# A change to a kernel

A Trainium2 kernel in Tile. Each change is traced through the code before it is run; then its result is given, and at the end why.

## The inputs

From the reference program:

~~~python
D_MODEL = 1024
BATCH = 1
SEQ = 512
DEPTH = 1
D_MIX = D_MODEL
GDN_HEADS = 4
GDN_HEAD_DIM = 128
GDN_WIDTH = GDN_HEADS * GDN_HEAD_DIM
CONV_WIDTH = 5
CHUNK = 64
SWA_HEADS = 8
SWA_HEAD_DIM = 64
SWA_WIDTH = SWA_HEADS * SWA_HEAD_DIM
DILATION_PATTERNS = ((128, 1), (512, 4), (2048, 16))
BAND_BLOCK = 64
REL_BUCKETS = 32
REL_MAX_DISTANCE = 1024
D_FF = 2816
EPS = 1e-6
NEG_BIG = -1e30
SPLITS = (3 * GDN_WIDTH, GDN_WIDTH, 2 * GDN_HEADS, 2 * GDN_HEADS, 3 * SWA_WIDTH)
N_IN = sum(SPLITS)
kernel_name = "hybrid_gdn_dilated_swa_macaron"
_drawn_inputs = setup_inputs
def setup_inputs(seed: int = 0) -> dict:
    key = jax.random.key(seed)
    ks = jax.random.split(key, 24)
    f32 = jnp.float32
    def dense(k, shape, fan_in):
        return jax.random.normal(k, shape, f32) * (fan_in ** -0.5)
    def gain(k, shape):
        return 1.0 + 0.02 * jax.random.normal(k, shape, f32)
    x = jax.random.normal(ks[0], (BATCH, SEQ, D_MODEL), f32)
    ffn1_norm = gain(ks[1], (DEPTH, D_MODEL))
    ffn1_w_gate = dense(ks[2], (DEPTH, D_MODEL, D_FF), D_MODEL)
    ffn1_w_up = dense(ks[3], (DEPTH, D_MODEL, D_FF), D_MODEL)
    ffn1_w_down = dense(ks[4], (DEPTH, D_FF, D_MODEL), D_FF)
    mix_norm = gain(ks[5], (DEPTH, D_MODEL))
    w_in = dense(ks[6], (DEPTH, D_MODEL, N_IN), D_MODEL)
    conv_w = dense(ks[7], (DEPTH, 3 * GDN_WIDTH, CONV_WIDTH), CONV_WIDTH)
    a_log = jnp.log(jax.random.uniform(ks[8], (DEPTH, 2, GDN_HEADS), f32, 1.0, 16.0))
    dt = jnp.exp(jax.random.uniform(ks[9], (DEPTH, 2, GDN_HEADS), f32, math.log(1e-3), math.log(1e-1)))
    dt_bias = dt + jnp.log(-jnp.expm1(-dt))
    gdn_norm_w = gain(ks[10], (DEPTH, GDN_HEAD_DIM))
    q_norm_w = gain(ks[11], (DEPTH, SWA_HEAD_DIM))
    k_norm_w = gain(ks[12], (DEPTH, SWA_HEAD_DIM))
    rel_bias = 0.2 * jax.random.normal(ks[13], (REL_BUCKETS, SWA_HEADS), f32)
    w_out = dense(ks[14], (DEPTH, D_MIX, D_MODEL), D_MIX)
    ffn2_norm = gain(ks[15], (DEPTH, D_MODEL))
    ffn2_w_gate = dense(ks[16], (DEPTH, D_MODEL, D_FF), D_MODEL)
    ffn2_w_up = dense(ks[17], (DEPTH, D_MODEL, D_FF), D_MODEL)
    ffn2_w_down = dense(ks[18], (DEPTH, D_FF, D_MODEL), D_FF)
    final_norm = gain(ks[19], (DEPTH, D_MODEL))
    return {"x": x, "ffn1_norm": ffn1_norm, "ffn1_w_gate": ffn1_w_gate, "ffn1_w_up": ffn1_w_up,
            "ffn1_w_down": ffn1_w_down, "mix_norm": mix_norm, "w_in": w_in, "conv_w": conv_w,
            "a_log": a_log, "dt_bias": dt_bias, "gdn_norm_w": gdn_norm_w, "q_norm_w": q_norm_w,
            "k_norm_w": k_norm_w, "rel_bias": rel_bias, "w_out": w_out, "ffn2_norm": ffn2_norm,
            "ffn2_w_gate": ffn2_w_gate, "ffn2_w_up": ffn2_w_up, "ffn2_w_down": ffn2_w_down,
            "final_norm": final_norm}
def setup_inputs(seed=0):
    import zlib
    import numpy as np
    out = dict(_drawn_inputs(seed))
    spreads = {}
    factors = {'ffn1_norm': 5.608,
     'mix_norm': 4.291,
     'gdn_norm_w': 6.895,
     'q_norm_w': 8.0,
     'k_norm_w': 8.0,
     'rel_bias': 11.54,
     'ffn2_norm': 7.77,
     'final_norm': 8.043}
    for name, (base, spread) in spreads.items():
        noise = np.random.default_rng([zlib.crc32(name.encode()), seed]).standard_normal(out[name].shape)
        drawn = base * np.exp(spread * noise) if base else spread * noise
        out[name] = jnp.asarray(drawn.astype(out[name].dtype))
    for name, factor in factors.items():
        out[name] = (out[name] * factor).astype(out[name].dtype)
    return out
~~~

## The kernel

This version passes the check below. Parts that the changes do not touch are left out, as marked.

~~~python
import math
from contextlib import ExitStack
import numpy as np
import concourse.bass as bass
import concourse.tile as tile
from concourse import mybir
from concourse._compat import with_exitstack
F32 = mybir.dt.float32
F32R = mybir.dt.float32r
AF = mybir.ActivationFunctionType
ALU = mybir.AluOpType
AX = mybir.AxisListType
P = 128
T = 512
NKT = 8
NF = 22
NH = 4
NC = 4
SB = 32
EPS = 1e-6
NEG = -1e30
C_F1, C_MIX, C_F2, C_FIN = 0, 8, 16, 24
C_CONV = 32
C_GDN, C_QN, C_KN = 92, 93, 94
C_ALOG, C_DT = 95, 103
# ... lines 26 to 32 stand in the diff
    def _call(self, f, *a, **k):
        if self.fixed and self.last is not None:
            with self.tc.issue_after(self.last.ins):
                self.last = f(*a, **k)
        else:
            self.last = f(*a, **k)
        return self.last
    def matmul(self, *a, **k):
        return self._call(self.te.matmul, *a, **k)
    def transpose(self, *a, **k):
        return self._call(self.te.transpose, *a, **k)
def interleave(streams):
    due = {i: 0.0 for i in range(len(streams))}
    need, events, t = {}, {}, 0.0
    while due:
# ... lines 48 to 56 left out
        y = next(streams[i], None)
        if y is None:
            del due[i]
        elif y[0] == "set":
            events[y[1]] = t + y[2]
        elif y[0] == "need":
# ... lines 63 to 67 left out
def encoder_layer(ctx, tc, xT, gu1, dn1, win, wab, wo1, wo2, gu2, dn2, cols, relb, masks, onehot, lnc, sel, out):
    nc = tc.nc
    te, ve, se, gp, sy = PEQueue(tc, nc.tensor), nc.vector, nc.scalar, nc.gpsimd, nc.sync
    const = ctx.enter_context(tc.tile_pool(name="const", bufs=1))
    xp_ = ctx.enter_context(tc.tile_pool(name="xp", bufs=1))
    wp = ctx.enter_context(tc.tile_pool(name="wp", bufs=2))
    WF = {"pool": None}
    tp = ctx.enter_context(tc.tile_pool(name="tp", bufs=2))
    ps = ctx.enter_context(tc.tile_pool(name="ps", bufs=2, space=bass.MemoryType.PSUM))
    dr = ctx.enter_context(tc.tile_pool(name="dr", bufs=1, space=bass.MemoryType.DRAM))
    def pmm(name):
        return ps.tile([P, T], F32, tag="mm", name=name, bufs=2)
# ... lines 80 to 97 stand in the diff
        return xp_.tile([P, T], dt, tag=tag, name=name or tag)
    x = [slot(f"x{k}") for k in range(NKT)]
    xh, xl = [None] * NKT, [None] * NKT
    R = const.tile([P, T], F32, name="R")
    col = const.tile([P, N_COLS], F32, name="col")
    wqk = const.tile([P, 2], F32, name="wqk")
    mk = const.tile([P, N_MASK], F32, name="mk")
    ones = const.tile([P, P], F32, name="ones")
    eps = const.tile([P, 1], F32, name="eps")
    sy.dma_start(out=x[0], in_=xT[0])
    gp.dma_start(out=col, in_=cols)
    gp.memset(ones, 1.0)
    gp.memset(eps, EPS)
    ve.tensor_scalar(out=wqk[:, 0:1], in0=col[:, C_QN:C_QN + 1], scalar1=-0.0625, scalar2=None, op0=ALU.mult)
    ve.tensor_scalar(out=wqk[:, 1:2], in0=col[:, C_KN:C_KN + 1], scalar1=-0.5, scalar2=None, op0=ALU.mult)
    LE = "natural_log_exp_and_others"
    act = {"silu": [], "pre": None, "nm": 0}
    def silu(o, i):
        act["silu"].append(se.activation(o, i, AF.Silu))
    def preload():
        with ExitStack() as es:
            for i in act["silu"][-8:]:
                es.enter_context(tc.issue_after(i.ins))
            act["pre"] = se.preload_act_table_set(LE)
        act["silu"] = []
    def lx(*a, **k):
        with tc.issue_after(act["pre"].ins):
            return se.activation(*a, **k)
    cnt = [0]
    def wload(src, n, k, big=False, parts=1, then=None):
# ... lines 128 to 132 left out
        raw = pool.tile([P, sz], F32, tag=tg + "raw", name="wraw", bufs=br)
        hi = pool.tile([P, sz], F32R, tag=tg + "hi", name="whi", bufs=bs)
        lo = pool.tile([P, sz], F32R, tag=tg + "lo", name="wlo", bufs=bs)
        sv = src.rearrange("p a b -> p (a b)")
        cnt[0] += 1
        eng = ve if big and (cnt[0] % 2 or cnt[0] == 2) else gp
        for i in range(parts):
            s = slice(i * w // parts, (i + 1) * w // parts)
# ... lines 141 to 148 left out
            se.copy(hi[:, s], raw[:, s])
# ... lines 150 to 155 left out
        ve.tensor_tensor(out=o, in0=a, in1=b.bitcast(F32), op=ALU.subtract)
    def split(hi, lo, src):
        se.copy(hi, src)
        sub(lo, src, hi)
    def mm3(o, wh, wl, rh, rl, start, stop):
        te.matmul(o, lhsT=wh, rhs=rh, start=start, stop=False)
        te.matmul(o, lhsT=wh, rhs=rl, start=False, stop=False)
        act["mm"] = te.matmul(o, lhsT=wl, rhs=rh, start=False, stop=stop)
    def rsq(o, src, n, tag="sq"):
# ... lines 165 to 167 left out
        lx(o, src, AF.Ln, bias=eps, scale=1.0 / n)
        lx(o, o, AF.Exp, scale=-0.5)
        se.activation(a, o, AF.Square, scale=1.0 / math.sqrt(n))
        ve.scalar_tensor_tensor(out=a, in0=src, scalar=n * EPS, in1=a, op0=ALU.add, op1=ALU.mult)
        ve.scalar_tensor_tensor(out=o, in0=a, scalar=-3.0, in1=o, op0=ALU.add, op1=ALU.mult)
    class Norm:
        def __init__(self, ccol):
            self.acc = tmp("ssq", "ssq", bufs=1)
            self.c = ccol
        def add(self, k, do_split=True):
            self.sq(k)
            if do_split:
                self.split(k)
        def sq(self, k):
            if k == 0:
                se.activation(self.acc, x[0], AF.Square)
            else:
                sq = tmp("sq", "sq")
                se.activation(sq, x[k], AF.Square)
                gp.tensor_tensor(out=self.acc, in0=self.acc, in1=sq, op=ALU.add)
        def split(self, k):
            w = col[:, self.c + k:self.c + k + 1]
            xh[k], xl[k] = slot(f"xh{k}", dt=F32R), slot(f"xl{k}", dt=F32R)
            self.last = se.mul(xh[k], x[k], w)
# ... lines 192 to 198 stand in the diff
            ve.tensor_scalar(out=R, in0=R, scalar1=-0.5, scalar2=None, op0=ALU.mult)
    def ffn(gu, dn, norm, nxt, then=None, late=False):
        with tc.tile_pool(name="wf", bufs=2, reuse_waits="tile") as wf, \
                tc.tile_pool(name="hp", bufs=1, reuse_waits="tile") as hp:
            WF["pool"] = wf
            hh = [hp.tile([P, T], F32R, name=f"hh{f}") for f in range(NF)]
            hl = [hp.tile([P, T], F32R, name=f"hl{f}") for f in range(NF)]
            for f in range(NF):
                pg, pu = palt("pg"), palt("pu")
                for j, pt in ((0, pg), (1, pu)):
                    if f == 0 and late:
                        for u in (0, 4):
                            wh, wl = wload(gu[f, j, :, u:u + 4], 4, P)
                            for k in range(u, u + 4):
                                mm3(pt, wh[:, k - u], wl[:, k - u], xh[k], xl[k], k == 0, k == NKT - 1)
                        continue
                    first = then if f == 0 and j == 0 else None
                    wh, wl = wload(gu[f, j], NKT, P, True, 2 if first else 1, first)
                    for k in range(NKT):
                        mm3(pt, wh[:, k], wl[:, k], xh[k], xl[k], k == 0, k == NKT - 1)
                if f == 0:
                    if then is not None or late:
                        with tc.issue_after(norm.last.ins):
                            for k in range(NKT):
                                norm.sq(k)
# ... lines 224 to 230 left out
            for d in range(NKT):
                pd = palt("pd")
                for f0, n in ((0, 8), (8, 8), (16, 6)):
                    wh, wl = wload(dn[d, :, f0:f0 + n], n, P, True)
                    for i in range(n):
                        f = f0 + i
                        mm3(pd, wh[:, i], wl[:, i], hh[f], hl[f], f == 0, f == NF - 1)
                ve.scalar_tensor_tensor(out=x[d], in0=pd, scalar=0.5, in1=x[d], op0=ALU.mult, op1=ALU.add)
# ... lines 239 to 245 left out
    ident = mk[:, M_ID:M_ID + P]
# ... lines 247 to 255 left out
    with ExitStack() as mctx:
        mp = mctx.enter_context(tc.tile_pool(name="mp", bufs=1, reuse_waits="tile"))
        def mt(shape, name, tag=None, dt=F32, bufs=1):
            return mp.tile(shape, dt, name=name, tag=tag or name, bufs=bufs)
# ... lines 260 to 267 left out
        def run(g):
            for _ in g:
                pass
        te.fixed = True
        def bias():
            rb = mt([32, 8], "rb")
            gp.dma_start(out=rb, in_=relb)
            for i in range(2):
# ... lines 276 to 280 left out
                pv = pat("pv")
# ... lines 282 to 295 left out
        qT = mt([P, NH, T], "qT")
        kT = mt([P, NH, T], "kT")
        ktok = mt([P, NH, NC, P], "ktok")
        vtok = mt([P, NH, NC, P], "vtok")
        M = [mt([P, NH * NC, P], f"M{d}") for d in range(2)]
        def conv(j, dst):
            pt = pmm("pc")
            yield from proj(pt, j)
# ... lines 304 to 306 left out
            ve.tensor_tensor(out=xp[:, 2:T + 2], in0=pt, in1=R, op=ALU.mult)
            cw = C_CONV + j * 5
            se.mul(dst, xp[:, 0:T], col[:, cw:cw + 1])
            for t in range(1, 5):
                ve.scalar_tensor_tensor(out=dst, in0=xp[:, t:t + T], scalar=col[:, cw + t:cw + t + 1], in1=dst,
                                        op0=ALU.mult, op1=ALU.add)
        def to_tok(srcT, dst):
            pt = pat("ptr")
            for c in range(NC):
                te.transpose(out=pt[:, c * P:(c + 1) * P], in_=srcT[:, c * P:(c + 1) * P], identity=ident)
            se.copy(dst.rearrange("p c d -> p (c d)"), pt)
        sm = mctx.enter_context(tc.tile_pool(name="sm", bufs=1, reuse_waits="tile"))
        def smt(n):
            return sm.tile([P, 32], F32, name=n)
        def v8(t):
            return t.rearrange("p (c h) -> p c h", c=NC)
        def dhc(t):
            return t.rearrange("p (d h c) -> p d h c", d=2, h=NH)
        vb = {}
        def proj_v(pr):
            pt = pfl("pvb")
            yield from proj(pt, 24 + pr)
            u = tmp("g", "vbT")
            ve.tensor_tensor(out=u, in0=pt, in1=R, op=ALU.mult)
            yield 0.0, 1.5
            ptv = pat("ptv")
            for c in range(NC):
                te.transpose(out=ptv[:, c * P:(c + 1) * P], in_=u[:, c * P:(c + 1) * P], identity=ident)
            for hh in range(2):
                t = slot(f"x{2 * pr + hh}", "vb", F32R).rearrange("p (j e) -> p j e", j=4)
                src = ptv.rearrange("p (j e) -> p j e", j=4)[:, :, hh * 64:(hh + 1) * 64]
                se.copy(t[:, :, 0:64], src)
                sub(t[:, :, 64:128], src, t[:, :, 0:64])
                vb[2 * pr + hh] = t
            yield 0.43, 0.0
        k0 = conv(4, kT[:, 0])
        for _ in range(4):
            next(k0)
        n2.rstd()
        run(k0)
        run(conv(0, qT[:, 0]))
        v0 = proj_v(0)
        for _ in range(4):
# ... lines 350 to 356 stand in the diff
        ve.tensor_copy(abT, pabT[:, 0:64])
        abv = abT.rearrange("p (c s h) -> p c s h", c=NC, s=2)
        av, bv = abv[:, :, 0, :], abv[:, :, 1, :]
        gt = mt([P, T], "gt", tag="ql")
        a_t, ax, y, s_, s2, acc, bx, by = (gt[:, 32 * i:32 * i + 32] for i in range(8))
        g0 = s2
        beta = smt("beta")
        ea = sm.tile([P, 8], F32, name="ea")
        lx(ea, col[:, C_ALOG:C_ALOG + 8], AF.Exp)
        ve.tensor_tensor(out=v8(a_t), in0=av, in1=col[:, C_DT:C_DT + 8].unsqueeze(1).broadcast_to([P, NC, 8]), op=ALU.add)
        ve.scalar_tensor_tensor(out=ax, in0=a_t, scalar=-1.0, in1=a_t, op0=ALU.mult, op1=ALU.max)
        lx(y, ax, AF.Exp, scale=-1.0)
        ve.tensor_scalar(out=s_, in0=y, scalar1=2.0, scalar2=None, op0=ALU.add)
        ve.reciprocal(s_, s_)
        ve.tensor_tensor(out=s_, in0=s_, in1=y, op=ALU.mult)
        ve.tensor_tensor(out=s2, in0=s_, in1=s_, op=ALU.mult)
        ve.tensor_scalar(out=acc, in0=s2, scalar1=2.0 / 19.0, scalar2=2.0 / 17.0, op0=ALU.mult, op1=ALU.add)
        for n in (15, 13, 11, 9, 7, 5, 3, 1):
            ve.tensor_tensor(out=acc, in0=acc, in1=s2, op=ALU.mult)
            ve.tensor_scalar(out=acc, in0=acc, scalar1=2.0 / n, scalar2=None, op0=ALU.add)
        ve.tensor_tensor(out=acc, in0=acc, in1=s_, op=ALU.mult)
        ve.scalar_tensor_tensor(out=acc, in0=a_t, scalar=0.0, in1=acc, op0=ALU.max, op1=ALU.add)
        ve.scalar_tensor_tensor(out=v8(g0), in0=v8(acc), scalar=-1.0,
                                in1=ea.unsqueeze(1).broadcast_to([P, NC, 8]), op0=ALU.mult, op1=ALU.mult)
        ve.scalar_tensor_tensor(out=v8(bx), in0=bv, scalar=-1.0, in1=bv, op0=ALU.mult, op1=ALU.max)
        lx(by, bx, AF.Exp, scale=-1.0)
        ve.tensor_scalar(out=v8(bx), in0=bv, scalar1=0.0, scalar2=None, op0=ALU.min)
        lx(bx, bx, AF.Exp)
        ve.tensor_scalar(out=by, in0=by, scalar1=1.0, scalar2=None, op0=ALU.add)
        ve.reciprocal(by, by)
        ve.tensor_tensor(out=bx, in0=bx, in1=by, op=ALU.mult)
        g = smt("g")
        for d in range(2):
            for src, dst in ((g0, g), (bx, beta)):
                ve.tensor_copy(dhc(dst)[:, d], v8(src)[:, :, d * NH:(d + 1) * NH].rearrange("p c h -> p h c"))
        run(conv(5, kT[:, 1]))
        run(v0)
        bias()
# ... lines 395 to 401 stand in the diff
                          start=True, stop=True)
        cs = sm.tile([P, 96], F32, name="cs")
        act["dexp"] = lx(cs, pcs[:, 0:96], AF.Exp)
        neg_eg, c1, bdec = smt("neg_eg"), smt("c1"), smt("bdec")
        ve.tensor_scalar(out=neg_eg, in0=cs[:, 0:32], scalar1=-1.0, scalar2=None, op0=ALU.mult)
        def sc(t, d, h, c, base=0):
            i = base + d * 16 + h * 4 + c
            return t[:, i:i + 1]
        def decay(h):
            for d in range(2):
                gb = mt([P, T], "gb", tag="L", bufs=3)
                for c in range(NC):
                    if d:
                        se.mul(gb[:, c * P:(c + 1) * P], INC[d], sc(g, d, h, c))
# ... lines 416 to 422 stand in the diff
            with tc.issue_after(act["dexp"].ins):
                silu(t, t)
        zs_d = dr.tile([NH, P, T], F32, name="zs_d")
        def proj_z(h):
            pt = pfl("pz")
            yield from proj(pt, 12 + h)
            z = tmp("g", "z")
            ve.tensor_tensor(out=z, in0=pt, in1=R, op=ALU.mult)
            silu1(z)
            sy.dma_start(out=zs_d[h], in_=z)
        int_d = dr.tile([NC, P, 8, P], F32, name="int_d")
        D1 = dr.tile([2, 16, 4, SB * SB], F32, name="D1")
        ZA = dr.tile([2, 16, 4, SB * SB], F32, name="ZA")
        ZB = dr.tile([2, 16, 4, SB * SB], F32, name="ZB")
        wk = sm.tile([P, 16], F32, name="wk")
        wq = sm.tile([P, 16], F32, name="wq")
        n2k = sm.tile([P, 16], F32, name="n2k")
        def gram_in(h):
            sqs = []
            for t in (kT, qT):
                silu1(t[:, h])
                sq = tmp("sq", "sq2")
                se.activation(sq, t[:, h], AF.Square)
                sqs.append(sq)
# ... lines 447 to 463 stand in the diff
            for c in range(NC):
                s = slice(c * P, (c + 1) * P)
                te.matmul(pkq[:, s], lhsT=kT[:, h, s], rhs=qT[:, h, s], start=True, stop=True)
            for d in range(2):
                decv = M[d][:, h * NC:(h + 1) * NC, :]
                itr = tmp("u", "itr").rearrange("p (c i) -> p c i", c=NC)
                itv = itr if d == 0 else itr[:, ::-1, :]
                ve.tensor_tensor(out=itv, in0=pkq.rearrange("p (c i) -> p c i", c=NC),
                                 in1=INC[d].unsqueeze(1).broadcast_to([P, NC, P]), op=ALU.mult)
                gp.tensor_tensor(out=itv, in0=itv, in1=decv, op=ALU.mult)
                sy.dma_start(out=int_d[:, :, d * NH + h, :].rearrange("s p i -> p s i"), in_=itr)
                for c in range(NC):
                    ve.scalar_tensor_tensor(out=decv[:, c, :], in0=pkk[:, c * P:(c + 1) * P],
                                            scalar=sc(c1, d, h, c), in1=decv[:, c, :], op0=ALU.mult, op1=ALU.mult)
        decay(0)
        decay(1)
        run(conv(6, kT[:, 2]))
        decay(2)
        decay(3)
        sqs = gram_in(0)
        run(conv(2, qT[:, 2]))
        gram(0, sqs)
        sqs = gram_in(1)
        run(conv(7, kT[:, 3]))
        gram(1, sqs)
        sqs = gram_in(2)
        run(conv(3, qT[:, 3]))
        gram(2, sqs)
        v1 = proj_v(1)
        for _ in range(4):
            next(v1)
        sqs = gram_in(3)
        gram(3, sqs)
        run(v1)
        for d in range(2):
            for b in range(4):
                s = slice(b * SB, (b + 1) * SB)
                sy.dma_start(out=D1[d, :, b, :].rearrange("m (r c) -> r m c", r=SB), in_=M[d][s, :, s])
        for d in range(2):
            for p2 in range(2):
                l0, h0 = p2 * 64, p2 * 64 + SB
                r0, c0 = (h0, l0) if d == 0 else (l0, h0)
                gp.memset(M[d][r0:r0 + SB, :, c0:c0 + SB], 0.0)
            r0, c0 = (64, 0) if d == 0 else (0, 64)
            gp.memset(M[d][r0:r0 + 64, :, c0:c0 + 64], 0.0)
        ivn, hlf, t16 = sm.tile([P, 16], F32, name="ivn"), sm.tile([P, 16], F32, name="hlf"), sm.tile([P, 16], F32, name="t16")
        gp.memset(hlf, 0.5)
        gp.tensor_tensor(out=ivn, in0=wk, in1=hlf, op=ALU.pow)
        ve.reciprocal(t16, ivn)
        ve.tensor_tensor(out=t16, in0=t16, in1=wk, op=ALU.mult)
        ve.tensor_tensor(out=ivn, in0=ivn, in1=t16, op=ALU.add)
        pend = {}
        def proj_pair_qk(pr):
            ts = pend[pr] = []
            for isq in (True, False):
                pt = pmm("pqk")
# ... lines 520 to 522 left out
                sq = tmp("sq", "sq4")
                se.activation(sq, t, AF.Square)
                ts.append((isq, t, sq))
        def proj_pair_n(pr):
# ... lines 527 to 529 left out
            for isq, t, sq in ts:
# ... lines 531 to 534 left out
                rs = tmp("g", "rsb")
                rsq(rs, pn, 64.0)
                n = mt([P, T], "qn" if isq else "kn")
                ve.scalar_tensor_tensor(out=n[:, ::-1] if isq else n, in0=t,
                                        scalar=wqk[:, 0:1] if isq else wqk[:, 1:2], in1=rs, op0=ALU.mult, op1=ALU.mult)
                qkn[isq] = n
            yield ("set", f"norm{pr}", 6.0)
        qkn = {}
        def split_pair():
            qn, kn = qkn[True], qkn[False]
            QA = [mt([P, T], f"QA{i}", dt=F32R) for i in range(2)]
            KA = [mt([P, T], f"KA{i}", dt=F32R) for i in range(2)]
            ql = mt([P, T], "ql", dt=F32R)
            for i in range(2):
                me = slice(64 * i, 64 * i + 64)
                ot = slice(64 - 64 * i, 128 - 64 * i)
                se.copy(QA[i][me, :], qn[me, :])
                se.copy(KA[i][me, :], kn[me, :])
                ve.tensor_copy(QA[i][ot, :], qn[me, :])
                sub(KA[i][ot, :], kn[me, :], KA[i][me, :])
                sub(ql[me, :], qn[me, :], QA[i][me, :])
            return {True: QA, False: KA, "ql": ql}
        MM = mt([P, 2, SB, SB], "MM", tag="S2")
        ZZ = mt([P, 2, SB, SB], "ZZ", tag="S3")
        Mb, Mt, Zs, ZsT = MM[:, 0], MM[:, 1], ZZ[:, 0], ZZ[:, 1]
        stp = tmp("ssq", "stp", bufs=1)
# ... lines 561 to 564 left out
        gp.memset(Zs.rearrange("p r c -> p (r c)")[:, 0:SB * SB:SB + 1], 1.0)
        for s in range(SB - 1):
            nr, ncol = s + 1, SB - 1 - s
            ts = []
            for e in range(min(2, nr)):
                ne = (nr - e + 1) // 2
                t = stp[:, 256 * e:256 * e + ne * ncol].rearrange("p (r c) -> p r c", c=ncol)
                rs_ = slice(e, nr, 2)
                ve.tensor_tensor(out=t, in0=Zs[:, rs_, s:s + 1].broadcast_to([P, ne, ncol]),
                                 in1=Mt[:, s:s + 1, s + 1:SB].broadcast_to([P, ne, ncol]), op=ALU.mult)
                ts.append((rs_, t))
            for rs_, t in ts:
                ve.tensor_tensor(out=Zs[:, rs_, s + 1:SB], in0=Zs[:, rs_, s + 1:SB], in1=t, op=ALU.subtract)
# ... lines 578 to 580 left out
        ZTt = mt([P, 2, 16, 64], "ZT", tag="S4")
        ZT = [ZTt[:, d] for d in range(2)]
        for d in range(2):
            Zd, ZTd = (ZA, ZB) if d == 0 else (ZB, ZA)
            z0, z1 = ((0, SB), (SB, 64)) if d == 0 else ((SB, 64), (0, SB))
            for p2 in range(2):
                gp.memset(ZT[d][p2 * 64 + z0[0]:p2 * 64 + z0[1], :, z1[0]:z1[1]], 0.0)
            for b in range(4):
                s = slice(b * SB, (b + 1) * SB)
# ... lines 590 to 654 stand in the diff
            def vtr():
                h, vT = tr.pop(0)
                pt = pat("ptr")
                for c in range(NC):
                    te.transpose(out=pt[:, c * P:(c + 1) * P], in_=vT[:, c * P:(c + 1) * P], identity=ident)
                for c in range(NC):
                    ve.tensor_scalar(out=vtok[:, h, c, :], in0=pt[:, c * P:(c + 1) * P],
                                     scalar1=ivn[:, h * 4 + c:h * 4 + c + 1], scalar2=0.5, op0=ALU.mult, op1=ALU.mult)
                return 0.43, 0.0
            for h in range(NH):
                vT = mt([P, T], "vT", tag="L", bufs=3)
                yield from conv(8 + h, vT)
                silu1(vT)
                tr.append((h, vT))
# ... lines 669 to 677 left out
            yield ("set", "vtok", 2.0)
            yield from proj_pair_n(0)
            yield from proj_v(2)
            for pr in range(1, 4):
                yield from proj_pair_qk(pr)
                yield from proj_pair_n(pr)
                if pr == 1:
                    yield from proj_v(3)
# ... lines 686 to 692 stand in the diff
            its, rs, vds, vns = {}, {}, {}, {}
            order = sorted((10 * s + 5 * d + 2 * stage, s, d, stage) for s in range(NC) for d in range(2)
                           for stage in range(5))
            for _, s, d, stage in order:
                c = s if d == 0 else NC - 1 - s
                cc = slice(c * P, (c + 1) * P)
                if s % 2 == 0 and (d, stage) == (s // 2, 0):
                    it_ = mt([P, 2, 8, P], "int", tag="S2")
                    for i in range(2):
                        sy.dma_start(out=it_[:, i], in_=int_d[s + i])
                        its[s + i] = it_[:, i]
# ... lines 704 to 749 stand in the diff
        oh_, ol_ = [None] * 8, [None] * 8
        def o_post():
            ve.tensor_scalar(out=wq, in0=wq, scalar1=128.0 * EPS, scalar2=None, op0=ALU.mult)
            ve.scalar_tensor_tensor(out=ss_o, in0=ss_o, scalar=1.0 / 128.0, in1=wq, op0=ALU.mult, op1=ALU.add)
            lx(rs_o, ss_o, AF.Ln)
            lx(rs_o, rs_o, AF.Exp, scale=-0.5)
            ve.tensor_tensor(out=t16, in0=rs_o, in1=rs_o, op=ALU.mult)
            ve.tensor_tensor(out=t16, in0=t16, in1=ss_o, op=ALU.mult)
            ve.scalar_tensor_tensor(out=rs_o, in0=t16, scalar=-3.0, in1=rs_o, op0=ALU.add, op1=ALU.mult)
            zr = mt([P, NH, T], "zr", tag="M0")
            gp.dma_start(out=zr, in_=zs_d.rearrange("h p t -> p h t"))
            goh = mt([P, NH, T], "goh", tag="ktok", dt=F32R)
            gol = mt([P, NH, T], "gol", tag="vtok", dt=F32R)
            for h in range(NH):
                for c in range(NC):
                    i = h * 4 + c
                    o = otok[:, h, c, :]
# ... lines 767 to 775 stand in the diff
                yield 0.43, 3.0
            yield ("set", "opost", 3.0)
        mx = mt([P, 64], "mx")
        den = mt([P, 32], "den")
        rd_d = dr.tile([8, T], F32, name="rd_d")
        obs = []
        def fin(pr):
            oh_[4 + pr], ol_[4 + pr] = slot(f"xh{pr}", "oh", F32R), slot(f"xl{pr}", "ol", F32R)
            split(oh_[4 + pr], ol_[4 + pr], obs[pr])
        def att():
            S, PTs, ous = {}, {}, {}
            def score(n):
                pr, hh, it = n // 8, (n // 4) % 2, n % 4
                h, qk = 2 * pr + hh, S["qk"]
                me = slice(64 * hh, 64 * hh + 64)
                ts_ = slice(it * P, (it + 1) * P)
                if it == 0:
                    S["bw"] = mt([P, 896], "bw", bufs=2)
                    vsrc = vec_d[h:h + 1, :]
                    gp.dma_start(out=S["bw"], in_=bass.AP(tensor=vsrc.tensor, offset=vsrc.offset, ap=[[1, P], [1, 896]]))
                pS = pfl("pS")
                te.matmul(pS, lhsT=qk[True][hh][:, ts_], rhs=qk[False][hh], start=True, stop=False)
                te.matmul(pS, lhsT=qk["ql"][me, ts_], rhs=qk[False][hh][me, :], start=False, stop=True)
                L = S[n] = mt([P, T], "L", bufs=3)
                ve.tensor_tensor_reduce(out=L, in0=pS, in1=S["bw"][:, 128 * it:128 * it + T], op0=ALU.add, op1=ALU.max,
                                        scale=1.0, scalar=NEG, accum_out=mx[:, n:n + 1])
                ve.tensor_scalar(out=mx[:, 32 + n:33 + n], in0=mx[:, n:n + 1], scalar1=-1.0, scalar2=None, op0=ALU.mult)
                lx(L, L, AF.Exp, bias=mx[:, 32 + n:33 + n], accum_out=den[:, n:n + 1])
            def flip(n):
                half = (n // 2) % 2
                if n % 2 == 0:
                    PTs[n // 2] = mt([P, 2, 4, 256], "PT", tag="PT" if half == 0 else "S3", dt=F32R)
                PTh, PTl = PTs[n // 2][:, 0], PTs[n // 2][:, 1]
                L = S.pop(n)
                pT = pat("pT")
                for jt in range(4):
                    te.transpose(out=pT[:, jt * P:(jt + 1) * P], in_=L[:, jt * P:(jt + 1) * P], identity=ident)
                pTv = pT.rearrange("p (j i) -> p j i", j=4)
                d_ = slice((n % 2) * P, (n % 2 + 1) * P)
                se.copy(PTh[:, :, d_], pTv)
                sub(PTl[:, :, d_], pTv, PTh[:, :, d_])
            def mix(n2):
                h, half = n2 // 2, n2 % 2
                pr, hh = h // 2, h % 2
                me = slice(64 * hh, 64 * hh + 64)
                if n2 % 4 == 0:
                    ous[pr] = tmp("xp", "ou", T + 4)[:, 0:T]
# ... lines 823 to 836 stand in the diff
                pdt = pat("pdt")
                te.transpose(out=pdt[0:8, 0:P], in_=dsl, identity=ident)
                dT = tmp("sq", "dT")[0:8, 0:P]
                ve.tensor_copy(dT, pdt[0:8, 0:P])
                gp.dma_start(out=rd_d[2 * pr:2 * pr + 2, :].rearrange("h (i t) -> (h i) t", i=4), in_=dT)
                rdb = tmp("u", "rdb")
                for hh in range(2):
                    rs_ = rd_d[2 * pr + hh:2 * pr + hh + 1, :]
                    gp.dma_start(out=rdb[64 * hh:64 * hh + 64, :],
                                 in_=bass.AP(tensor=rs_.tensor, offset=rs_.offset, ap=[[0, 64], [1, T]]))
                ob = slot(f"x{2 * pr}", "ob")
                ve.tensor_tensor(out=ob[:, ::-1], in0=ous[pr], in1=rdb, op=ALU.mult)
                obs.append(ob)
            for n in range(32 + 3):
# ... lines 851 to 861 left out
                if n >= 3 and (n - 3) % 2:
                    mix((n - 3) // 2)
                    yield 0.75, 0.0
                    if (n - 3) % 8 == 7:
                        pr = (n - 3) // 8
                        close(pr)
                        yield 0.1, 0.0
                        if pr == 2:
# ... lines 870 to 873 left out
                        if pr >= 2:
                            fin(pr)
                yield 0.0, ATG
        n3 = Norm(C_F2)
        xa = []
        def out_a():
            yield ("need", "opost")
            yield ("need", "fin")
            for i in range(2):
                xa.append(mt([P, 4, T], f"xa{i}", tag=("kT", "qT")[i]))
                gp.dma_start(out=xa[i], in_=x_d[4 * i:4 * i + 4].rearrange("k p t -> p k t"))
            for d in range(NKT):
                pd = pmm("pd")
# ... lines 887 to 895 left out
        te.fixed = False
        for d in range(NKT):
            x[d] = slot(f"x{d}")
            pd = palt("pout")
# ... lines 900 to 911 left out
        ve.scalar_tensor_tensor(out=y, in0=x[d], scalar=col[:, C_FIN + d:C_FIN + d + 1], in1=R, op0=ALU.mult, op1=ALU.mult)
        (sy, se)[d % 2].dma_start(out=out[d], in_=y)
def _bucket(rel):
# ... lines 915 to 917 left out
    me = nb // 2
# ... lines 919 to 963 left out
def kernel(**inputs):
# ... lines 965 to 968 left out
    args = [nc.dram_tensor("in_" + n, arrays[n].shape, mybir.dt.from_np(arrays[n].dtype), kind="ExternalInput").ap()
            for n in _NAMES]
    args.append(nc.dram_tensor("out_y", (NKT, P, T), F32, kind="ExternalOutput").ap())
# ... lines 972 to 976 left out
~~~

## The check

Each version is built for the chip and then run in the instruction-level simulator with its race detector on. The run must end, and the outputs must be finite and agree with the reference within bounds. A version can fail by a data race, a semaphore race, a deadlock, NaN or inf, wrong values, a read of memory that it has not written, or a refusal by the build. The simulator fills memory that was never written with NaN and refuses most reads of bytes that still belong to an earlier tile. Tile gives a tile its slot at its first write; tiles of one tag take their slots in the order in which the code first writes them, while other ready work may be reordered; a deadlock over slots is found when the kernel is built. The race detector takes semaphore waits and drains, with what follows from them, as order. Queue order serves between TensorE's matmuls and transposes, except in the row-tile case below; on another engine it does not order a compute instruction's write after an earlier compute instruction's read, whatever the distance. It also counts as data races, when nothing orders them, two engines on one PSUM bank and 32-partition quadrant, reads included; two matmuls from different row tiles of one tiling mode into one bank and quadrant; and two Pool instructions in which different Q7 cores both read or both write the same 16 partitions, the cores being counted from each operand's start partition. A wait on an engine's compute instruction covers its earlier compute instructions. Most reads of SBUF or PSUM bytes last written under another tensor's name are refused, padding included.

## Change 1, to the kernel above

~~~diff
--- before.py
+++ after.py
@@ -26,7 +26,7 @@
 N_COLS = 111
 M_TLE, M_TGE, M_TGT, M_TLT, M_ID, M_BLK = 0, 128, 256, 384, 512, 640
 N_MASK = 768
-LV0, LVG, SCG, ATG = 60,2,2,1
+LV0, LVG, SCG, ATG = 45,0.5,0.8,1
 class PEQueue:
     def __init__(self, tc, te):
         self.tc, self.te, self.fixed, self.last = tc, te, False, None
@@ -80,18 +80,15 @@
     def pfl(name):
         return ps.tile([P, T], F32, tag="fl", name=name, bufs=2)
     def pat(name):
-        return ps.tile([P, T], F32, tag="at", name=name, bufs=2)
-    ring = ps.tile([P, T], F32, tag="g0", name="ring", bufs=1)
-    pov = ps.tile([P, T], F32, tag="g1", name="pov", bufs=1)
-    rpos = [0]
-    def pg1(name):
-        i = rpos[0] % 4
-        rpos[0] += 1
-        return ring[:, i * P:(i + 1) * P]
+        return ps.tile([P, T], F32, tag="at", name=name, bufs=1)
+    def pov(name):
+        return ps.tile([P, T], F32, tag="ov", name=name, bufs=1)
+    def prg(name):
+        return ps.tile([P, T], F32, tag="rg", name=name, bufs=2)
     nalt = [0]
     def palt(name):
         nalt[0] += 1
-        return (pmm, pfl, pat)[nalt[0] % 3](name)
+        return (pmm, pfl, prg)[nalt[0] % 3](name)
     def tmp(tag, name, n=T, dt=F32, bufs=2):
         return tp.tile([P, n], dt, tag=tag, name=name, bufs=bufs)
     def slot(tag, name=None, dt=F32):
@@ -192,7 +189,7 @@
             ve.scalar_tensor_tensor(out=xl[k], in0=x[k], scalar=w, in1=xh[k].bitcast(F32),
                                     op0=ALU.mult, op1=ALU.subtract)
         def rstd(self):
-            pr = pat("pr")
+            pr = pov("pr")
             te.matmul(pr, lhsT=ones, rhs=self.acc, start=True, stop=True)
             preload()
             rsq(R, pr, 1024.0)
@@ -350,7 +347,7 @@
             next(v0)
         ab = tmp("u", "ab")[0:32, :]
         ve.tensor_tensor(out=ab, in0=pab[0:32, :], in1=R[0:32, :], op=ALU.mult)
-        pabT = pg1("pabT")
+        pabT = prg("pabT")
         for c in range(NC):
             te.matmul(pabT[:, c * 16:(c + 1) * 16], lhsT=ab[:, c * P:(c + 1) * P], rhs=sel_s, start=True, stop=True)
         abT = sm.tile([P, 64], F32, name="abT")
@@ -395,7 +392,7 @@
         run(conv(1, qT[:, 1]))
         INC = (mk[:, M_TLE:M_TLE + P], mk[:, M_TGE:M_TGE + P])
         EXC = (mk[:, M_TGT:M_TGT + P], mk[:, M_TLT:M_TLT + P])
-        pcs = pg1("pcs")
+        pcs = prg("pcs")
         for d in range(2):
             for i, lt in enumerate((INC[d], EXC[d], ones)):
                 te.matmul(pcs[:, i * 32 + d * 16:i * 32 + d * 16 + 16], lhsT=lt, rhs=g[:, d * 16:(d + 1) * 16],
@@ -416,7 +413,7 @@
                     else:
                         ve.tensor_scalar(out=gb[:, c * P:(c + 1) * P], in0=INC[d], scalar1=sc(g, d, h, c), scalar2=None,
                                          op0=ALU.mult)
-                pdc = pat("pdc")
+                pdc = (pat, pov)[d]("pdc")
                 te.matmul(pdc, lhsT=EXC[d], rhs=gb, start=True, stop=True)
                 act["dexp"] = lx(M[d][:, h * NC:(h + 1) * NC, :].rearrange("p c i -> p (c i)"), pdc, AF.Exp)
         def silu1(t):
@@ -447,17 +444,19 @@
             return sqs
         def gram(h, sqs):
             hc = slice(h * 4, h * 4 + 4)
-            for sq, w in zip(sqs, (wk, wq)):
-                pss = pg1("pss")
+            pss = prg("pss")
+            for i, sq in enumerate(sqs):
                 for c in range(NC):
-                    te.matmul(pss[:, c:c + 1], lhsT=sq[:, c * P:(c + 1) * P], rhs=ones[:, 0:1], start=True, stop=True)
-                ve.tensor_scalar(out=w[:, hc], in0=pss[:, 0:4], scalar1=EPS, scalar2=None, op0=ALU.add)
+                    te.matmul(pss[:, 4 * i + c:4 * i + c + 1], lhsT=sq[:, c * P:(c + 1) * P], rhs=ones[:, 0:1],
+                              start=True, stop=True)
+            for i, w in enumerate((wk, wq)):
+                ve.tensor_scalar(out=w[:, hc], in0=pss[:, 4 * i:4 * i + 4], scalar1=EPS, scalar2=None, op0=ALU.add)
             ve.reciprocal(n2k[:, hc], wk[:, hc])
             ve.tensor_tensor(out=dhc(c1)[:, :, h], in0=dhc(beta)[:, :, h],
                              in1=n2k[:, hc].unsqueeze(1).broadcast_to([P, 2, NC]), op=ALU.mult)
             ve.tensor_tensor(out=dhc(bdec)[:, :, h], in0=dhc(c1)[:, :, h], in1=dhc(cs[:, 32:64])[:, :, h], op=ALU.mult)
             to_tok(kT[:, h], ktok[:, h])
-            pkk, pkq = pat("pkk"), pat("pkq")
+            pkk, pkq = prg("pkk"), pov("pkq")
             for c in range(NC):
                 s = slice(c * P, (c + 1) * P)
                 te.matmul(pkk[:, s], lhsT=kT[:, h, s], rhs=kT[:, h, s], start=True, stop=True)
@@ -590,65 +589,88 @@
                 sb = slice((b % 2) * SB, (b % 2) * SB + SB)
                 sy.dma_start(out=M[d][s, :, s], in_=Zd[d, :, b, :].rearrange("m (r c) -> r m c", r=SB))
                 sy.dma_start(out=ZT[d][s, :, sb], in_=ZTd[d, :, b, :].rearrange("m (r c) -> r m c", r=SB))
-        def level_a(d, p2, q):
-            l0, h0 = p2 * 64, p2 * 64 + SB
-            src, dst = (l0, h0) if d == 0 else (h0, l0)
-            ss, ds_ = slice(src, src + SB), slice(dst, dst + SB)
-            sT = slice(src % 64, src % 64 + SB)
-            ms = slice(q * 4, q * 4 + 4)
-            pl = pg1("pl")
-            for i in range(4):
-                m = q * 4 + i
-                te.matmul(pl[ds_, i * SB:(i + 1) * SB], lhsT=M[d][ss, m, ds_], rhs=ZT[d][ss, m, sT],
-                          start=True, stop=True, tile_position=(src, dst))
-            tt = mt([P, P], "tt", tag="vd", bufs=4)
-            se.copy(tt[ds_, :], pl[ds_, :])
-            yield
-            pd = pg1("pl2")
-            for i in range(4):
-                m = q * 4 + i
-                cs_ = slice(i * SB, (i + 1) * SB)
-                te.matmul(pd[ss, cs_], lhsT=tt[ds_, cs_], rhs=M[d][ds_, m, ds_],
-                          start=True, stop=True, tile_position=(dst, src))
-                if p2 == d:
-                    te.matmul(pd[ds_, cs_], lhsT=M[d][ds_, m, ds_], rhs=tt[ds_, cs_],
-                              start=True, stop=True, tile_position=(dst, dst))
-            ve.tensor_scalar(out=M[d][ss, ms, ds_], in0=pd[ss, :].rearrange("p (m c) -> p m c", m=4),
-                             scalar1=-1.0, scalar2=None, op0=ALU.mult)
-            if p2 == d:
-                ve.tensor_scalar(out=ZT[d][ds_, ms, sT], in0=pd[ds_, :].rearrange("p (m c) -> p m c", m=4),
-                                 scalar1=-1.0, scalar2=None, op0=ALU.mult)
-        def level_b(d, q):
-            src, dst = (0, 64) if d == 0 else (64, 0)
-            ss, ds_ = slice(src, src + 64), slice(dst, dst + 64)
-            pl = pg1("pl3")
-            for i in range(2):
-                m = q * 2 + i
-                te.matmul(pl[ds_, i * 64:(i + 1) * 64], lhsT=M[d][ss, m, ds_], rhs=ZT[d][ss, m, :],
-                          start=True, stop=True, tile_position=(src, dst))
-            tt = mt([P, P], "tt", tag="vd", bufs=4)
-            se.copy(tt[ds_, :], pl[ds_, :])
-            yield
-            pd = pg1("pl4")
-            for i in range(2):
-                m = q * 2 + i
-                te.matmul(pd[ss, i * 64:(i + 1) * 64], lhsT=tt[ds_, i * 64:(i + 1) * 64], rhs=M[d][ds_, m, ds_],
-                          start=True, stop=True, tile_position=(dst, src))
-            ve.tensor_scalar(out=M[d][ss, q * 2:q * 2 + 2, ds_], in0=pd[ss, :].rearrange("p (m c) -> p m c", m=2),
-                             scalar1=-1.0, scalar2=None, op0=ALU.mult)
+        def level_a1(tt, q):
+            pl = prg("pl")
+            for p2 in range(2):
+                for d in range(2):
+                    l0, h0 = p2 * 64, p2 * 64 + SB
+                    src, dst = (l0, h0) if d == 0 else (h0, l0)
+                    ss, ds_ = slice(src, src + SB), slice(dst, dst + SB)
+                    sT = slice(src % 64, src % 64 + SB)
+                    for i in range(8):
+                        m = q * 8 + i
+                        te.matmul(pl[ds_, i * SB:(i + 1) * SB], lhsT=M[d][ss, m, ds_], rhs=ZT[d][ss, m, sT],
+                                  start=True, stop=True, tile_position=(src, dst))
+            se.mul(tt, pl[:, 0:256], -1.0)
+        def level_a2(tt, q):
+            ms = slice(q * 8, q * 8 + 8)
+            pd = prg("pl2")
+            ev = []
+            for p2 in range(2):
+                for d in range(2):
+                    l0, h0 = p2 * 64, p2 * 64 + SB
+                    src, dst = (l0, h0) if d == 0 else (h0, l0)
+                    ss, ds_ = slice(src, src + SB), slice(dst, dst + SB)
+                    sT = slice(src % 64, src % 64 + SB)
+                    for i in range(8):
+                        m = q * 8 + i
+                        cs_ = slice(i * SB, (i + 1) * SB)
+                        te.matmul(pd[ss, cs_], lhsT=tt[ds_, cs_], rhs=M[d][ds_, m, ds_],
+                                  start=True, stop=True, tile_position=(dst, src))
+                        if p2 == d:
+                            te.matmul(pd[ds_, 256 + i * SB:256 + (i + 1) * SB], lhsT=M[d][ds_, m, ds_], rhs=tt[ds_, cs_],
+                                      start=True, stop=True, tile_position=(dst, dst))
+                    ev.append((M[d][ss, ms, ds_], pd[ss, 0:256]))
+                    if p2 == d:
+                        ev.append((ZT[d][ds_, ms, sT], pd[ds_, 256:512]))
+            for i, (o, p) in enumerate(ev):
+                p = p.rearrange("p (m c) -> p m c", m=8)
+                if i % 2:
+                    se.copy(o, p)
+                else:
+                    ve.tensor_copy(o, p)
+        def level_b1(tt, q):
+            pl = prg("pl3")
+            for d in range(2):
+                src, dst = (0, 64) if d == 0 else (64, 0)
+                ss, ds_ = slice(src, src + 64), slice(dst, dst + 64)
+                for i in range(8):
+                    m = q * 8 + i
+                    te.matmul(pl[ds_, i * 64:(i + 1) * 64], lhsT=M[d][ss, m, ds_], rhs=ZT[d][ss, m, :],
+                              start=True, stop=True, tile_position=(src, dst))
+            se.mul(tt, pl, -1.0)
+        def level_b2(tt, q):
+            pd = prg("pl4")
+            for d in range(2):
+                src, dst = (0, 64) if d == 0 else (64, 0)
+                ss, ds_ = slice(src, src + 64), slice(dst, dst + 64)
+                for i in range(8):
+                    m = q * 8 + i
+                    te.matmul(pd[ss, i * 64:(i + 1) * 64], lhsT=tt[ds_, i * 64:(i + 1) * 64], rhs=M[d][ds_, m, ds_],
+                              start=True, stop=True, tile_position=(dst, src))
+            for d in range(2):
+                src, dst = (0, 64) if d == 0 else (64, 0)
+                ss, ds_ = slice(src, src + 64), slice(dst, dst + 64)
+                o, p = M[d][ss, q * 8:q * 8 + 8, ds_], pd[ss, :].rearrange("p (m c) -> p m c", m=8)
+                if d:
+                    se.copy(o, p)
+                else:
+                    ve.tensor_copy(o, p)
         def levels():
             yield 0.0, LV0
-            for q in range(8):
-                if q < 4:
-                    gens = [level_a(d, p2, q) for p2 in range(2) for d in range(2)]
-                else:
-                    gens = [level_b(d, 2 * (q - 4) + e) for e in range(2) for d in range(2)]
-                for g_ in gens:
-                    next(g_)
-                yield 0.85, LVG
-                for g_ in gens:
-                    run(g_)
-                yield 1.1, LVG
+            tts = mt([P, 4, T], "tts", tag="S2")
+            for q in range(2):
+                level_a1(tts[:, q, 0:256], q)
+                yield 1.7, LVG
+            for q in range(2):
+                level_a2(tts[:, q, 0:256], q)
+                yield 2.5, LVG
+            for q in range(2):
+                level_b1(tts[:, 2 + q], q)
+                yield 1.7, LVG
+            for q in range(2):
+                level_b2(tts[:, 2 + q], q)
+                yield 1.7, LVG
             yield from scan()
         def proj_x():
             tr = []
@@ -686,7 +708,7 @@
             yield ("set", "proj", 0.0)
             yield from out_a()
         otok = mt([P, NH, NC, P], "otok", tag="S4")
-        st = [[mt([P, P], f"st{d}{h}") for h in range(NH)] for d in range(2)]
+        st = [mt([P, NH, P], f"st{d}") for d in range(2)]
         ss_o = sm.tile([P, 16], F32, name="ss_o")
         def scan():
             yield ("need", "vtok")
@@ -704,46 +726,55 @@
                 if (stage < 2 and s == 0) or (stage == 3 and s == NC - 1):
                     continue
                 first = s < NC // 2
+                pt = prg("ps")
                 for h in range(NH):
-                    o = otok[:, h, c, :]
                     m = h * NC + c
-                    p = pg1("ps")
+                    p = pt[:, h * P:(h + 1) * P]
                     if stage == 0:
-                        te.matmul(p, lhsT=kT[:, h, cc], rhs=st[d][h], start=True, stop=True)
-                        rs[d, h] = mt([P, P], "r", bufs=4)
-                        ve.scalar_tensor_tensor(out=rs[d, h], in0=p, scalar=sc(neg_eg, d, h, c),
-                                                in1=vtok[:, h, c, :], op0=ALU.mult, op1=ALU.add)
+                        te.matmul(p, lhsT=kT[:, h, cc], rhs=st[d][:, h], start=True, stop=True)
                     elif stage == 1:
-                        te.matmul(p, lhsT=qT[:, h, cc], rhs=st[d][h], start=True, stop=True)
-                        if first:
-                            ve.tensor_scalar(out=o, in0=p, scalar1=sc(cs, d, h, c), scalar2=None, op0=ALU.mult)
-                        else:
-                            ve.scalar_tensor_tensor(out=o, in0=p, scalar=sc(cs, d, h, c), in1=o,
-                                                    op0=ALU.mult, op1=ALU.add)
+                        te.matmul(p, lhsT=qT[:, h, cc], rhs=st[d][:, h], start=True, stop=True)
                     elif stage == 2:
-                        te.matmul(p, lhsT=M[d][:, m, :], rhs=rs[d, h] if s else vtok[:, h, c, :],
-                                  start=True, stop=True)
-                        if s < NC - 1:
-                            vds[d, h] = mt([P, P], "vd", bufs=4)
-                            se.mul(vds[d, h], p, sc(bdec, d, h, c))
-                        vns[d, h] = mt([P, P], "vn", bufs=4)
-                        se.mul(vns[d, h], p, sc(c1, d, h, c))
+                        te.matmul(p, lhsT=M[d][:, m, :], rhs=rs[d, h] if s else vtok[:, h, c, :], start=True, stop=True)
                     elif stage == 3:
                         te.matmul(p, lhsT=ktok[:, h, c, :], rhs=vds[d, h], start=True, stop=True)
-                        if s == 0:
-                            ve.tensor_copy(st[d][h], p)
-                        else:
-                            ve.scalar_tensor_tensor(out=st[d][h], in0=st[d][h], scalar=sc(cs, d, h, c, 64),
-                                                    in1=p, op0=ALU.mult, op1=ALU.add)
                     else:
                         te.matmul(p, lhsT=its[s][:, d * NH + h, :], rhs=vns[d, h], start=True, stop=True)
-                        if s == 0:
-                            ve.tensor_copy(o, p)
-                        else:
-                            ve.tensor_tensor(out=o, in0=o, in1=p, op=ALU.add)
-                        if not first:
+                p4 = pt.rearrange("p (h e) -> p h e", h=NH)
+                o4 = otok[:, :, c, :]
+                for h in range(NH):
+                    p, o = pt[:, h * P:(h + 1) * P], otok[:, h, c, :]
+                    if stage == 0:
+                        rs[d, h] = mt([P, P], "r", bufs=4)
+                        ve.scalar_tensor_tensor(out=rs[d, h], in0=p, scalar=sc(neg_eg, d, h, c), in1=vtok[:, h, c, :],
+                                                op0=ALU.mult, op1=ALU.add)
+                    elif stage == 1 and not first:
+                        ve.scalar_tensor_tensor(out=o, in0=p, scalar=sc(cs, d, h, c), in1=o, op0=ALU.mult, op1=ALU.add)
+                    elif stage == 2 and s < NC - 1:
+                        vds[d, h] = mt([P, P], "vd", bufs=4)
+                        se.mul(vds[d, h], p, sc(bdec, d, h, c))
+                    elif stage == 3 and s > 0:
+                        ve.scalar_tensor_tensor(out=st[d][:, h], in0=st[d][:, h], scalar=sc(cs, d, h, c, 64), in1=p,
+                                                op0=ALU.mult, op1=ALU.add)
+                if stage == 1 and first:
+                    ve.tensor_tensor(out=o4, in0=p4, in1=dhc(cs[:, 0:32])[:, d, :, c:c + 1].broadcast_to([P, NH, P]),
+                                     op=ALU.mult)
+                elif stage == 2:
+                    for h in range(NH):
+                        vns[d, h] = mt([P, P], "vn", bufs=4)
+                        se.mul(vns[d, h], pt[:, h * P:(h + 1) * P], sc(c1, d, h, c))
+                elif stage == 3 and s == 0:
+                    ve.tensor_copy(st[d], p4)
+                elif stage == 4:
+                    if s == 0:
+                        ve.tensor_copy(o4, p4)
+                    else:
+                        ve.tensor_tensor(out=o4, in0=o4, in1=p4, op=ALU.add)
+                    if not first:
+                        for h in range(NH):
                             i = h * 4 + c
-                            se.activation(p, o, AF.Square, accum_out=ss_o[:, i:i + 1])
+                            se.activation(pt[:, h * P:(h + 1) * P], otok[:, h, c, :], AF.Square,
+                                          accum_out=ss_o[:, i:i + 1])
                 yield 0.85, SCG
             yield from o_post()
         rs_o = sm.tile([P, 16], F32, name="rs_o")
@@ -767,9 +798,10 @@
                     ve.tensor_scalar(out=o, in0=o, scalar1=rs_o[:, i:i + 1], scalar2=-0.5, op0=ALU.mult, op1=ALU.mult)
             yield 0.0, 6.0
             for h in range(NH):
+                pt = prg("pto")
                 for c in range(NC):
-                    te.transpose(out=ring[:, c * P:(c + 1) * P], in_=otok[:, h, c, :], identity=ident)
-                ve.scalar_tensor_tensor(out=zr[:, h], in0=ring, scalar=col[:, C_GDN:C_GDN + 1], in1=zr[:, h],
+                    te.transpose(out=pt[:, c * P:(c + 1) * P], in_=otok[:, h, c, :], identity=ident)
+                ve.scalar_tensor_tensor(out=zr[:, h], in0=pt, scalar=col[:, C_GDN:C_GDN + 1], in1=zr[:, h],
                                         op0=ALU.mult, op1=ALU.mult)
                 oh_[h], ol_[h] = goh[:, h], gol[:, h]
                 split(oh_[h], ol_[h], zr[:, h])
@@ -823,14 +855,15 @@
                 ou = ous[pr]
                 PTh, PTl = PTs[n2][:, 0], PTs.pop(n2)[:, 1]
                 hs = slice(half * 256, half * 256 + 256)
+                pv = pov("pov")[:, 0:256]
                 for jt in range(4):
                     if jt < 3:
-                        te.matmul(pov[:, hs], lhsT=vb[h][:, jt, :], rhs=PTh[:, jt, :], start=(jt == 0), stop=False)
-                    te.matmul(pov[0:64, hs], lhsT=vb[h][:, jt, 0:64], rhs=PTl[:, jt, :], start=False, stop=False)
-                te.matmul(pov[:, hs], lhsT=vb[h][:, 3, :], rhs=PTh[:, 3, :], start=False, stop=True)
+                        te.matmul(pv, lhsT=vb[h][:, jt, :], rhs=PTh[:, jt, :], start=(jt == 0), stop=False)
+                    te.matmul(pv[0:64, :], lhsT=vb[h][:, jt, 0:64], rhs=PTl[:, jt, :], start=False, stop=False)
+                te.matmul(pv, lhsT=vb[h][:, 3, :], rhs=PTh[:, 3, :], start=False, stop=True)
                 tl = tmp("sq", "tl")
-                se.copy(tl[0:64, 0:256], pov[64:128, hs])
-                ve.tensor_tensor(out=ou[me, hs], in0=pov[0:64, hs], in1=tl[0:64, 0:256], op=ALU.add)
+                se.copy(tl[0:64, 0:256], pv[64:128, :])
+                ve.tensor_tensor(out=ou[me, hs], in0=pv[0:64, :], in1=tl[0:64, 0:256], op=ALU.add)
             def close(pr):
                 dsl = den[:, pr * 8:(pr + 1) * 8]
                 ve.reciprocal(dsl, dsl)
~~~

### Trace

1. The hunks in order.
   - Constants `LV0, LVG, SCG` change pacing only.
   - PSUM tags: `at` drops to one slot. `ring` (g0) and `pov` (g1) go. New tags are `ov` (one slot) and `rg` (two). `palt` now rotates mm/fl/rg.
   - `rstd` takes `ov`; `pabT` and `pcs` take `rg`; `pdc` alternates `at`/`ov`.
   - `gram`: one `pss` tile with columns 0:8; `pkk` in `rg`, `pkq` in `ov`.
   - Levels: `level_a`/`level_b` become `level_a1/a2/b1/b2`, with one bank per phase and SBUF `tts` on tag S2.
   - Scan: `st` becomes two [P,4,P] tiles, with one `rg` bank per stage for four heads.
   - `o_post` transposes into `rg`. `mix` uses a fresh `ov` tile each time.

2. PSUM space. Each [P,512] fp32 tile is 2 KiB, one bank. After: mm 2, fl 2, at 1, ov 1, rg 2, which is 8. Before: 2+2+2+1+1, also 8. It fits exactly.

3. SBUF. `tts` is 4*512*4 = 8192 bytes; `MM` on S2 is 2*32*32*4 = 8192, and `int` is 2*8*128*4 = 8192. The slot does not grow. `st` goes from eight 512-byte tiles to two of 2048, the same 4096. `MM` is used before `levels`, and `int` is first written in `scan`, after the last use of `tts` in `level_b2`, so the S2 order has no cycle.

4. Small users. In `gram`, `pss` columns 4i+c for i=0,1 cover 0..7; the reads `pss[:, 4*i:4*i+4]` match. The live tiles are `pss` and `pkk` in `rg`, `pkq` in `ov`, and the `to_tok` tile in `at`. `pss` is drained by two `tensor_scalar` instructions that wait on nothing later, so neither slot can be stuck. `pdc` is drained by one Exp. Lines 531 to 534, where `pn` is obtained, are left out, so its tag cannot be judged.

5. `level_a1`. Could two row tiles meet in a quadrant of `pl`? The tile position is `(src, dst)`, rows then columns, and the output is `pl[ds_]`.
   - p2=0,d=0: src 0, dst 32, so row 0 writes quadrant 32.
   - p2=0,d=1: src 32, dst 0, so row 32 writes quadrant 0.
   - p2=1,d=0: src 64, dst 96, so row 64 writes quadrant 96.
   - p2=1,d=1: src 96, dst 64, so row 96 writes quadrant 64.
   Each quadrant has one row tile. Columns run from 0:32 (i=0) through 128:160 (i=4) to 224:256 (i=7), so `se.mul(tt, pl[:, 0:256], -1.0)` reads only written bytes.

6. `level_a2`. The same question for `pd`, whose first matmul has position `(dst, src)` and output `pd[ss, cs_]`, and whose second, under `p2 == d`, has `(dst, dst)` and output `pd[ds_, 256 + ...]`.
   - p2=0,d=0 (src 0, dst 32): row 32 writes quadrant 0, columns 0:256; row 32 also writes quadrant 32, columns 256:512.
   - p2=0,d=1 (src 32, dst 0): row 0 writes quadrant 32, columns 0:256.
   - p2=1,d=0 (src 64, dst 96): row 96 writes quadrant 64, columns 0:256.
   - p2=1,d=1 (src 96, dst 64): row 64 writes quadrant 96, columns 0:256, and quadrant 64, columns 256:512.
   Quadrant 32 of this bank is written by row tiles 32 and 0, and quadrant 64 by row tiles 96 and 64. Both use the 32x32 tiling (K=32, M=32).

7. Does anything order them? The neighbours on TensorE are, at p2=0,d=0,i=7, `te.matmul(pd[ds_, 256 + i * SB:...], ... tile_position=(dst, dst))`, row tile 32 into partitions 32:64, columns 480:512. The next instruction is p2=0,d=1,i=0: `te.matmul(pd[ss, cs_], ... tile_position=(dst, src))`, row tile 0 into partitions 32:64, columns 0:32. No evacuation stands between them, because `ev` is only walked after all four blocks. Operands `tt` and `M` were ready before the phase. Each block reads `M[d][ds_, m, ds_]`, a diagonal block that nothing writes in this phase, so no other engine's wait falls between. `te.fixed` adds only an issue-order edge. The Trainium skill's PSUM page says that different row tiles may not access one bank at once and that software must synchronise them; it measured a collision in one bank and quadrant even at disjoint columns. Tile gives two TensorE writes only queue order.

8. What removed code did here. In old `level_a`, each (d,p2) wrote its `pd` slice of `ring` and then `ve.tensor_scalar` read it. All slices lay in one tensor and one bank, so the next block's matmuls waited for that VectorE read, which itself waited for the earlier matmuls. Row tile 32 was therefore finished before row tile 0 started on quadrant 32. Gathering four blocks into one tile removes those waits.

9. `level_b1`/`level_b2`. b1: row 0 writes 64:128, row 64 writes 0:64. b2: row 64 writes 0:64, row 0 writes 64:128. Each half has one row tile. Eight blocks of 64 columns fill 512, and `tts[:, 2 + q]` is fully written.

10. `level_a2` evacuation. ScalarE and VectorE both read quadrants 32 and 64, but Tile serialises two engines on one bank of a tensor. Signs: `tt` = -pl, so `pd` is already negated and a plain copy agrees with the old -1.0.

11. Scan and `mix`. `dhc(cs[:, 0:32])[:, d, :, c:c + 1]` is [P,4,1], index d*16+h*4+c, the same as `sc(cs, d, h, c)`. The fp32 Square into `pt` is legal for ScalarE. In `mix`, jt=0 starts over all 128 partitions, and later matmuls have start=False in a bank with no other open group; contraction is 128 rows, so no row tiles arise. Four transposes cover `pto` before it is read.

12. Weighing. Space, slot order and values show no printed fault. The conflict in `level_a2` occurs for q=0 and q=1 on every schedule, since the two writes are adjacent with no wait. It is forecast to be reported as a data race on the PSUM bank. The remaining doubt is a slot deadlock in unseen lines, now that `at` has one slot.

Verdict before the run: it fails with a data race (chance of passing: 4 in 100).

### Result

The version failed with a data race.

~~~text
PsumBankConflict: PSUM bank conflict (core 0): PE WRITE(pl2_4073) and the earlier PE WRITE(pl2_4073) both use PSUM bank 3, partitions 32-63, and nothing orders them: the earlier instruction is PE instruction #2260 and engine PE is only synchronized with PE instructions through #2200. PSUM collision: two Tensor Engine matmuls from different row tiles (stationary operands at SBUF partitions 32 and 0, tiling mode 32x32) write the same PSUM bank quadrant (partitions 32-63 and 32-63) without ordering. The PE array runs different row tiles of one tiling mode concurrently; on trn2 this is NRT error 1004 (PSUM_COLLISION) at 4 or more fp32 columns per matmul and silently wrong sums at 1-2 columns.
Prior Instruction I-4089 :  PE Matmult out=[dt.float32@pl2_4073_set+16864:[[512, 32], [1, 32]]] in=[dt.float32@tts_3981_set+65760:[[2048, 32], [1, 32]], dt.float32@M0_2544_set+66464:[[2048, 32], [1, 32]]] start_tensor_calc=True stop_tensor_calc=True tile_size=(32, 32) tile_position=(32, 32) 
Current Instruction I-4090 :  PE Matmult wait:S[DMAHW1_49]>=320 out=[dt.float32@pl2_4073_set+16384:[[512, 32], [1, 32]]] in=[dt.float32@M1_2545_set:[[2048, 32], [1, 32]], dt.float32@tts_3981_set:[[2048, 32], [1, 32]]] start_tensor_calc=True stop_tensor_calc=True tile_size=(32, 32) tile_position=(0, 32) 
~~~

## Trying a fix

Steps 6 and 7 hold: `pl2_4073`, partitions 32-63, gets I-4089 from row tile 32 at column 480 (16864 - 16384), then I-4090 from row tile 0 at column 0, unordered. Quadrant 64 repeats it. The `(dst, dst)` products need their own bank.

~~~diff
--- before.py
+++ after.py
@@ -605,5 +605,5 @@
         def level_a2(tt, q):
             ms = slice(q * 8, q * 8 + 8)
-            pd = prg("pl2")
+            pd, pz = prg("pl2"), prg("pl2z")
             ev = []
             for p2 in range(2):
@@ -619,9 +619,9 @@
                                   start=True, stop=True, tile_position=(dst, src))
                         if p2 == d:
-                            te.matmul(pd[ds_, 256 + i * SB:256 + (i + 1) * SB], lhsT=M[d][ds_, m, ds_], rhs=tt[ds_, cs_],
+                            te.matmul(pz[ds_, cs_], lhsT=M[d][ds_, m, ds_], rhs=tt[ds_, cs_],
                                       start=True, stop=True, tile_position=(dst, dst))
                     ev.append((M[d][ss, ms, ds_], pd[ss, 0:256]))
                     if p2 == d:
-                        ev.append((ZT[d][ds_, ms, sT], pd[ds_, 256:512]))
+                        ev.append((ZT[d][ds_, ms, sT], pz[ds_, 0:256]))
             for i, (o, p) in enumerate(ev):
                 p = p.rearrange("p (m c) -> p m c", m=8)
~~~

In `pd`, quadrants 0, 32, 64 and 96 now belong to row tiles 32, 0, 96 and 64; in `pz`, quadrants 32 and 64 belong to row tiles 32 and 64. No quadrant mixes row tiles. PSUM stays at eight banks. Both `rg` slots are live in `level_a2`, but each earlier `pl` is drained by its `se.mul`, so no cycle shows. The remaining risk is a fault in the scan or in left-out slot users that this race hid. Chance of passing: 85 in 100.

The patched version passed the check.

The pass confirms that the reported conflict is gone under the check; the patched version was not run on a chip. The patch cures it by placement and adds no wait for that purpose. It gives up an overlap: `pd` and `pz` fill both `rg` slots, so `level_a2` for q=1 must reuse slots drained by q=0's evacuation, which the forecast, naming only `pl`, leaves out. The other level phases show no second place to mend.

## Why change 1 failed

The case is decided by the message's rule, which the Trainium skill's PSUM page also states: two TensorE matmuls from different row tiles of one tiling mode may not write one PSUM bank and 32-partition quadrant unordered. Queue order does not serve there.

Formerly a VectorE `tensor_scalar` evacuated each block's part of `ring` before the next block's matmuls could write that bank.

A chip would be harmed by the failing version: the page reports error 1004 at four or more columns. The AWS rule it quotes bars different row tiles from the whole bank; the measured collision is per quadrant, and `pd` still mixes row tiles across quadrants (chip not run).

The trace in hindsight. Steps 6 to 8 decided it: they named the quadrant, the row tiles and the adjacent pair, all as reported, and the removed waits, which follow from the diff. Step 7 is false in "no other engine's wait falls between": I-4090 carries `wait:S[DMAHW1_49]>=320`, a DMA wait, though it does not order it after I-4089. Step 12's "adjacent with no wait" repeats the slip, and the fix's opening "Steps 6 and 7 hold" is too broad for step 7. Step 7 also blurs two measurements: the page's collisions at disjoint columns are between two different engines, and the collision between row tiles was measured separately. Step 10 is wrong on quadrant 64: `ev` entries 3 and 5 read it and both go to ScalarE, so only quadrant 32 is read by both engines. Step 7's "were ready before the phase" was not shown either; the M1 diagonal block comes by DMA. The recounted banks (8 before and after), 8192-byte S2 users and column ranges hold. Step 4 left the tag of `pn` open on unprinted lines. The builds of the failing and the patched version settle the slot-deadlock doubt, and the patched version's pass settles the rest of the change for the check. The quadrant 64 conflict of step 6 is gone there too.

To carry over. When tiled matmuls that were evacuated block by block are gathered into one PSUM tile, tabulate row tile against bank and output quadrant for every matmul, and, within one tiling mode, require one row tile per bank and quadrant or a real wait or an explicit drain between them; a wait on some other producer, such as a DMA, counts only if that producer's own waits covered the earlier matmul.
